# A change to a kernel

A Trainium2 kernel in raw Bass. Each change is traced through the code before it is run; then its result is given, and at the end why.

## The inputs

From the reference program:

~~~python
D_MODEL = 1024
BATCH = 1
SEQ = 256
DEPTH = 2
HEAD_DIM = 64
ATT_HEADS = D_MODEL // HEAD_DIM
ATT_WIDTH = ATT_HEADS * HEAD_DIM
ROT_DIM = HEAD_DIM // 4
ROPE_THETA = 500000.0
DILATED_PATTERNS = ((128, 1), (512, 4), (2048, 16))
MAX_REACH = 2048
Q_BLOCK = 128
SSM_WIDTH = D_MODEL // 2
SSM_GROUP = 16
SSM_GROUPS = SSM_WIDTH // SSM_GROUP
SSM_STATE = 64
POOL_WIDTH = 2 * D_MODEL
POOL_WINDOWS = (2, 4, 8, 16)
POOL_GROUP = POOL_WIDTH // len(POOL_WINDOWS)
EVEN_IN = 4 * ATT_WIDTH + 2 * SSM_WIDTH
EVEN_OUT = ATT_WIDTH + SSM_WIDTH
ODD_IN = 2 * POOL_WIDTH
N_EVEN = (DEPTH + 1) // 2
N_ODD = DEPTH // 2
RMS_EPS = 1e-6
RET_HEAD_DIM = 128
RET_WIDTH = D_MODEL // 2
RET_HEADS = RET_WIDTH // RET_HEAD_DIM
HGRN_HEAD_DIM = 128
HGRN_WIDTH = D_MODEL - RET_WIDTH
HGRN_HEADS = HGRN_WIDTH // HGRN_HEAD_DIM
MIX_WIDTH = RET_WIDTH + HGRN_WIDTH
IN_WIDTHS = [RET_WIDTH] * 4 + [HGRN_WIDTH] * 5
IN_COLS = sum(IN_WIDTHS)
RET_CHUNK = 128
HGRN_CHUNK = 64
ROPE_BASE = 10000.0
def setup_inputs(seed=0):
    out = dict(first_inputs(seed))
    for name, value in second_inputs(seed + 1).items():
        if name != "x":
            out[name + "_2"] = value
    return out
def setup_inputs(seed=0):
    import zlib
    import numpy as np
    out = dict(_drawn_inputs(seed))
    spreads = {}
    factors = {'ssm_a_re': 8.0,
     'ssm_glu_b': 5.917,
     'norm1_g_2': 2.822,
     'ret_norm_g_2': 6.363,
     'hgrn_norm_g_2': 6.573,
     'lower_bounds_2': 8.0,
     'norm2_g_2': 4.292,
     'final_norm_g_2': 2.832}
    for name, (base, spread) in spreads.items():
        noise = np.random.default_rng([zlib.crc32(name.encode()), seed]).standard_normal(out[name].shape)
        drawn = base * np.exp(spread * noise) if base else spread * noise
        out[name] = __import__('jax').numpy.asarray(drawn.astype(out[name].dtype))
    for name, factor in factors.items():
        out[name] = (out[name] * factor).astype(out[name].dtype)
    return out
~~~

## The kernel

This version passes the check below. Parts that the changes do not touch are left out, as marked.

~~~python
from contextlib import ExitStack
import math
from itertools import product
import numpy as np
import concourse.bass as bass
from concourse import mybir
F32 = mybir.dt.float32
F32R = mybir.dt.float32r
U8 = mybir.dt.uint8
ALU = mybir.AluOpType
ACT = mybir.ActivationFunctionType
X = mybir.AxisListType.X
P = 128
S = 256
D = 1024
NT = S // P
DC = D // P
# ... lines 18 to 25 left out
RH, RD = 4, 128
# ... lines 27 to 29 left out
RING = 6
EXTRA, EXTRA_AT = 4, 3584
# ... lines 32 to 44 left out
VEC = {}
# ... lines 46 to 53 left out
CON = {}
# ... lines 55 to 66 left out
    mult = (d <= 128).astype(float) + ((d % 4 == 0) & (d <= 512)) + ((d % 16 == 0) & (d <= 2048))
# ... lines 68 to 107 left out
        self.eng, self.sem, self.n = eng, sem, 0
# ... lines 109 to 116 left out
def build(nc, a, out):
    with ExitStack() as ctx:
        def sb(name, shape, dt=F32):
            return ctx.enter_context(nc.sbuf_tensor(name, shape, dt))
        def sem(name):
            return ctx.enter_context(nc.semaphore(name))
        WORK = 17920
        BOARD = WORK + DC * S
        shared = [("ring", [P, RING, SLOT]), ("xs", [P, NT, D]), ("board", [P, BOARD])]
        with ExitStack() as names:
            ring, xs, board = [names.enter_context(nc.sbuf_tensor(n, shape, F32)) for n, shape in shared]
        ring_r, xs_r, board_r = [sb(n + "_parts", shape, F32R) for n, shape in shared]
        work, work_r = board[:, 0:WORK], board_r[:, 0:WORK]
        xT, xT_r = [b[:, WORK:BOARD].rearrange("p (c s) -> p c s", c=DC) for b in (board, board_r)]
# ... lines 131 to 139 left out
        DP = [ctx.enter_context(nc.psum_tensor(f"dense{i}", [P, 2, 512], F32)) for i in range(2)]
        WB = [ctx.enter_context(nc.psum_tensor(f"bank{i}", [P, 512], F32)) for i in range(4)]
        def vc(name, c=None):
            lo, hi = VEC[name]
            return vec[:, lo:hi] if c is None else vec[:, lo + c:lo + c + 1]
        def cn(name):
            lo, hi = CON[name]
# ... lines 147 to 268 left out
        units = []
# ... lines 270 to 274 left out
        for lo in (4096, 0, 512, 1024, 1536, 2048, 2560, 4608, None, 3072, 3584):
            units.append(by_columns(a["ssm_glu_w"][0], SSM_W, 0, 512) if lo is None else by_columns(wi, D, lo, 512))
        for k0 in (8, 0, 4):
            units.append(by_rows(a["even_w_out"][0], k0, 4))
        for n in (3, 0, 1, 2, 4, 5, 6, 7):
            units.append(by_columns(a["odd_w_in"][0], D, 512 * n, 512))
        for g in range(4):
            units.append(by_columns(a["pool_w"][0][g], 512, 0, 512))
        for k in range(4):
            units.append(by_rows(a["odd_w_out"][0], 4 * k, 4))
        FIRST2, OUT2, MOE = [], [], []
        for l in range(2):
            FIRST2.append(len(units))
            for lo in (0, 2048, 2560, 3072, 3584, 512, 1024, 4096, 1536):
                units.append(by_columns(a["w_in_2"][l], D, lo, 512))
            OUT2.append(len(units))
            for k in (1, 0):
                units.append(by_rows(a["w_out_2"][l], 4 * k, 4))
            MOE.append(len(units))
            units += [None] * (6 * NE)
        TURNS = (NE - HEAD_E) // TURN_E
        landed = [sem(f"landed{i}") for i in range(RING + EXTRA)]
        unit_done = sem("unit_done")
        WHOLE = (FIRST2[1],)
        SPLIT = [u for u in range(1, len(units)) if units[u] and u not in WHOLE]
        LAST_X = 10
        user, place, high_place, slot_no, count_in, loads = [], [], [], [], [], [0] * (RING + EXTRA + 1)
        extras = []
        for u in range(len(units)):
            extra = [extra_slot(u - m) for m in MOE if 0 <= u - m < 6 * NE and extra_slot(u - m) is not None]
            two = u in SPLIT and 2 * units[u][1] * units[u][2] > SLOT
# ... lines 306 to 310 left out
        def ring_slot(t):
            turn = (t - SWITCH) % RING
            return t % (RING - 1) if t < SWITCH else RING - 1 if turn == RING - 1 else (SWITCH + turn) % (RING - 1)
        for u in range(len(units)):
            slot_no.append(RING + extras[u][0] if extras[u] else ring_slot(place[u]))
            loads[slot_no[u]] += 1
            count_in.append(loads[slot_no[u]])
# ... lines 318 to 324 stand in the diff
            return LAST_X + 1 if t == SWITCH + RING - 1 else user[t - RING] + 1
        def slot_of(u, parts=None):
            _, k, n = units[u]
            of = lambda mem, t, at=0: mem[:, ring_slot(t), at:at + k * n].rearrange("p (k n) -> p k n", k=k)
            if not parts:
                return of(ring, place[u])
            return of(ring_r, high_place[u], SLOT // 2 if high_place[u] == place[u] else 0), of(ring_r, place[u])
        def slot_mem(s):
            return ring[:, s, :] if s < RING else board[:, EXTRA_AT + (s - RING) * SLOT:EXTRA_AT + (s - RING + 1) * SLOT]
        hi_done = sem("hi_done")
        hi_half = sem("hi_half")
        lo_done = sem("lo_done")
        mix_lo_done = sem("mix_lo_done")
        g_hi_done = sem("g_hi_done")
        x_hi_done = sem("x_hi_done")
        x_lo_done = sem("x_lo_done")
        gs_lo_done = sem("gs_lo_done")
        yg_hi_done = sem("yg_hi_done")
        yg_lo_done = sem("yg_lo_done")
        g_lo_done = sem("g_lo_done")
        still_set = sem("still_set")
# ... lines 346 to 351 stand in the diff
        cmat_in = sem("cmat_in")
        pool_in = sem("pool_in")
        row_in = sem("row_in")
        act_own, dve_own, pool_own = sem("act_own"), sem("dve_own"), sem("pool_own")
        x_ready = sem("x_ready")
        x_half = sem("x_half")
        std_ready = sem("std_ready")
# ... lines 359 to 366 left out
        xt_ps = sem("xt_ps")
        xT_ready = sem("xT_ready")
# ... lines 369 to 467 left out
        def _(sp):
            sp.dma_start(vec[:], a["vectors"]).then_inc(vec_in, 16)
            for i in range(NT):
                sp.dma_start(x[:, i, :], a["x"][0][i * P:(i + 1) * P, :]).then_inc(x_in[i], 16)
            sp.dma_start(con[:, 0:P], a["constants"][:, 0:P]).then_inc(small_in, 16)
            src, _, _ = units[0]
            for k, landed_half in ((0, first_half), (4, landed[slot_no[0]])):
                sp.dma_start(slot_of(0)[:, k:k + 4], src[:, k:k + 4]).then_inc(landed_half, 16)
            def load(u):
                src, k, n = units[u]
# ... lines 478 to 484 stand in the diff
            for l in range(2):
                for u in range(FIRST2[l], OUT2[l]):
                    load(u)
                halves = [a[n][l].rearrange("e (p k) n -> e p k n", k=DC) for n in ("w_gate_2", "w_up_2")]
                down = a["w_down_2"][l].rearrange("e (z p r) n -> e p z r n", z=2, r=4)
                def load_moe(e, j, turn=None):
                    u = MOE[l] + j
                    s = slot_no[u]
                    if turn is not None:
                        sp.wait_ge(unit_done, turn * (6 * TURN_E) + (u - WHEEL + 1))
                    elif j > HALVED:
                        sp.wait_ge(unit_done, u - (WHEEL if j - HALVED > WHEEL else WHEEL + 2) + 1)
                    elif s >= RING:
                        if s == RING:
                            sp.wait_ge(gm_sb, 4 * (l + 1))
                        sp.wait_ge(*((unit_done, OUT2[l] + 1), (rp_ps, RH * (l + 1)), (ho_ps, l + 1), (lg_ps, l + 1))[s - RING])
                    else:
                        sp.wait_ge(unit_done, free_at(place[u]))
                    j = j % 6
                    if j < 4:
                        src = halves[j % 2][bass.ds(e, 1), :, 4 * (j // 2):4 * (j // 2) + 4, :]
                        src, dst = src.rearrange("o p k n -> (o p) k n"), slot_mem(s).rearrange("p (k n) -> p k n", k=4)
                    elif turn is None and e == NE - 1 and j == 5:
                        for n in range(4):
                            src = down[e, :, 1, n, :]
                            dst = slot_mem(s)[:, n * FF:(n + 1) * FF]
                            sp.dma_start(dst, src).then_inc(tail_in[n - 1] if n else landed[s], 16)
                        return
                    else:
                        src = down[bass.ds(e, 1), :, j - 4, :, :].rearrange("o p r n -> (o p) r n")
                        dst = slot_mem(s).rearrange("p (r n) -> p r n", r=4)
                    sp.dma_start(dst, src).then_inc(landed[s], 16)
                load_moe(0, 2)
                for u in range(OUT2[l], MOE[l]):
                    load(u)
                load_moe(0, 3)
                for j in range(6 * (HEAD_E + TURN_E)):
                    if j not in (2, 3, HALVED):
                        load_moe(j // 6, j)
                    if j in (1, ONCE):
                        sp.wait_ge(*((rot_done, 8 * (l + 1)) if j == 1 else (lg_exp, 2 * (l + 1))))
                        n = int(j == ONCE)
                        sp.dma_start(half_mem[n], down[HALVED // 6, :, 0, 2 * n:2 * n + 2, :].rearrange("p b n -> p (b n)")).then_inc(half_in[n], 16)
                with sp.Fori(1, TURNS) as turn:
# ... lines 529 to 532 left out
            for i in range(NT):
                for b in range(2):
                    half = slice(512 * b, 512 * b + 512)
                    sp.wait_ge(final_done, 2 * i + b + 1)
                    sp.dma_start(out[i * P:(i + 1) * P, half], xs[:, i, half]).then_inc(out_sent, 16)
            sp.wait_ge(out_sent, 16 * 2 * NT)
        @block.gpsimd
        def _(gp):
# ... lines 541 to 545 left out
            lo, hi = VEC["ssm_d"]
            for i in range(SL):
                gp.dma_start(skip[32 * i:32 * i + 32, :].rearrange("p (j c) -> p j c", j=4),
                             a["vectors"][:, lo:hi].rearrange("(j m) c -> m j c", j=4)).then_inc(skip_in, 16)
            gp.wait_ge(xt_ps, 4)
            gp.wait_ge(landed[slot_no[1]], 16)
            gp.dma_start(cmat, a["ssm_c"].rearrange("p (f t m) -> p f t m", f=2, t=SSM_TILES)).then_inc(cmat_in, 16)
            gp.wait_ge(rest_in, 16)
            for w, t in enumerate((q_tok, k_tok)):
                gp.wait_ge(dense_out, 3 + 2 * w)
                hv = t.rearrange("p i (h c) -> p i h c", c=HD)
                for i in range(NT):
# ... lines 558 to 565 left out
                    g.tensor_tensor(x1, t4[0], t4[1], ALU.subtract).then_inc(rope_done, 1)
                    g.tensor_tensor(x2, t4[2], t4[3], ALU.add).then_inc(rope_done, 1)
                    gp.wait_ge(rope_done, 4 * w + 2 * i + 2)
            for n in range(HEADS // 2):
# ... lines 570 to 574 left out
                if n == 3:
# ... lines 576 to 578 left out
                    g.tensor_tensor(gs_lo, gsT, gs_hi.bitcast(F32), ALU.subtract).then_inc(gs_lo_done, 1)
# ... lines 580 to 585 left out
            for l in range(2):
                for w, t in enumerate((rq_tok, rk_tok)):
                    gp.wait_ge(dense_out, 26 + 11 * l + (1, 8)[w])
                    hv = t.rearrange("p i (h c) -> p i h c", c=RD)
                    for i in range(NT):
# ... lines 591 to 598 left out
                        g.tensor_tensor(x1, t4[0], t4[1], ALU.subtract).then_inc(rot_done, 1)
# ... lines 600 to 614 left out
        def _(act):
# ... lines 616 to 643 left out
            def gain_high(i, at):
                for half in range(2):
                    c = slice(4 * half, 4 * half + 4)
                    act.wait_ge(gained, 2 * (at + i) + half + 1)
                    s.activation(xT_r[:, c, i * P:(i + 1) * P], xs[:].rearrange("p i (c s) -> p c i s", c=DC)[:, c, i, :],
                                 ACT.Copy).then_inc(gain_hi, 1)
            def tok_out(u, dst, lo, scale=1.0, d=None):
                act.wait_ge(unit_done, u + 1)
                s.activation(dst[:, :, lo:lo + 512], DP[u % 2 if d is None else d][:], ACT.Copy, scale=scale).then_inc(dense_out, 1)
# ... lines 653 to 671 left out
            act.wait_ge(xT_ready, 4)
            s.activation(x0_hi, xT[:], ACT.Copy).then_inc(x_hi_done, 1)
            for k in range(2):
                act.wait_ge(bmat_ps, 1)
                s.activation(bmat[:, 8 * k:8 * k + 8].rearrange("p t f m -> p (t f m)"), WB[k][:], ACT.Copy).then_inc(bmat_sb, 1)
# ... lines 677 to 680 left out
            def blocks_in(j):
                act.wait_ge(u_ps, 1)
                s.activation(u_blocks.rearrange("p (c j) b -> p j c b", j=4)[:, j],
                             WB[j][:, 0:S].rearrange("p (c b) -> p c b", c=4), ACT.Copy).then_inc(u_sb, 1)
            def bpow_transposed(k):
                act.wait_ge(bt_ps, k + 1)
                both = bass.AP(tensor=cs.tensor, offset=B_AT + 2 * k * P, ap=[[BOARD, P], [2048, 2], [P, 2], [1, P]])
                s.activation(both, WB[2 + k % 2][:].rearrange("p (f t n) -> p f t n", f=2, t=2), ACT.Copy).then_inc(bt_sb, 1)
# ... lines 689 to 692 left out
            def tokens_out(i):
                act.wait_ge(yt_ps, 1)
                s.activation(yg.rearrange("p c (b i) -> p i c b", i=SL)[:, i],
                             WB[i][:, 0:S].rearrange("p (c b) -> p c b", c=4), ACT.Copy).then_inc(yg_ready, 1)
# ... lines 697 to 704 left out
            def high_part(u):
                act.wait_ge(landed[slot_no[u]], 16 * count_in[u])
                if high_place[u] > place[u] and free_at(high_place[u]):
                    act.wait_ge(unit_done, free_at(high_place[u]))
                s.activation(slot_of(u, True)[0], slot_of(u), ACT.Copy).then_inc(hi_done, 1)
            def high_half(u, half):
                if half == 0:
                    act.wait_ge(landed[slot_no[u]], 16 * count_in[u])
# ... lines 713 to 719 stand in the diff
            act.wait_ge(unit_done, 1)
            s.activation(u_steps, DP[0][:].rearrange("p z (c b i) -> p (z c) i b", c=2, i=SL), ACT.Copy).then_inc(dense_out, 1)
            high_part(2)
            for j in range(4):
                blocks_in(j)
            high_part(3)
            for k in range(SSM_TILES // 2):
                bpow_transposed(k)
            tok_out(1, q_tok, 0, HD ** -0.5)
            high_part(4)
# ... lines 730 to 732 left out
            high_part(5)
            act.wait_ge(drive_ps, 4)
            tok_out(3, k_tok, 0)
            high_part(6)
# ... lines 737 to 739 left out
            high_part(7)
# ... lines 741 to 746 left out
            high_part(8)
            for b in range(8):
                act.wait_ge(qk_ps, b + 1)
                dst = (qT if b < 4 else kT)[:, 2 * (b % 4):2 * (b % 4) + 2, :]
                s.activation(dst, WB[b % 4][:].rearrange("p (c s) -> p c s", c=2), ACT.Copy).then_inc(qk_sb, 1)
                if b == 4:
                    s.activation(yg_hi, yg, ACT.Copy).then_inc(yg_hi_done, 1)
                if b == 5:
                    high_part(9)
# ... lines 756 to 758 left out
            high_part(10)
            act.wait_ge(unit_done, 9)
            for c in range(4):
                s.activation(sg[:, c, :], DP[0][:, c // 2, (c % 2) * S:(c % 2 + 1) * S], ACT.Sigmoid,
# ... lines 763 to 776 left out
            def pool_high(g):
                act.wait_ge(mixed, g + 1)
                s.activation(mix_hi[:, 4 * g:4 * g + 4, :], u_rows[g % 2][:, :, PAD:PAD + S], ACT.Copy).then_inc(mix_sb, 1)
# ... lines 780 to 782 left out
            for b in range(2):
                act.wait_ge(mix_ps, b + 1)
                s.activation(mix_hi[:, 12 + 2 * b:14 + 2 * b, :], WB[b][:].rearrange("p (c s) -> p c s", c=2),
                             ACT.Copy).then_inc(mix_sb, 1)
# ... lines 787 to 803 left out
            for g, more in enumerate(((24, 25), (26,), (27,), ())):
# ... lines 805 to 807 left out
                s.activation(g_hi[:, 4 * g:4 * g + 4, :], gT[:, 4 * g:4 * g + 4, :], ACT.Copy).then_inc(g_hi_done, 1)
# ... lines 809 to 826 left out
            for l in range(2):
                u = FIRST2[l]
                if l:
                    high_part(u + 1)
                    for i in range(NT):
                        for half in range(2):
                            c = slice(4 * half, 4 * half + 4)
                            act.wait_ge(full_ready, 2 * i + half + 1)
                            s.activation(xT_r[:, c, i * P:(i + 1) * P], xs[:].rearrange("p i (c s) -> p c i s", c=DC)[:, c, i, :],
                                         ACT.Copy).then_inc(full_hi, 1)
# ... lines 837 to 846 left out
                def mixed_keys(n):
# ... lines 848 to 852 left out
                    s.activation(kmix[n % 2].rearrange("p (m r n) -> p m r n", r=2, n=half),
                                 bass.AP(tensor=q2.tensor, offset=K2_AT, ap=dims), ACT.Copy).then_inc(km_ready, 1)
                def plain(n):
# ... lines 856 to 858 left out
                    for tl in range(NT):
                        src = WB[2 * (n % 2) + tl][:].rearrange("p (h t) -> p h t", h=RH)
                        if n in (0, LEVELS):
                            s.activation((cross if n else pairs)[:, tl], src, ACT.Copy).then_inc(lv_plain, 1)
                            continue
                        half = 1 << (n - 1)
                        for at in range(0, P, half):
                            rows, other = slice(at, at + half), slice(at ^ half, (at ^ half) + half)
# ... lines 867 to 890 left out
                for w, t in enumerate((rqT, rkT)):
                    act.wait_ge(rt_ps, 2 * l + w + 1)
                    for b in range(2):
                        s.activation(t[:, 2 * b:2 * b + 2, :], WB[b][:].rearrange("p (c s) -> p c s", c=2),
                                     ACT.Copy).then_inc(rt_sb, 1)
# ... lines 896 to 915 left out
                with act.Fori(0, NE) as e:
# ... lines 917 to 919 left out
                    s.activation(wselT, WB[1][:, 256:512].rearrange("p (i s) -> p i s", i=NT), ACT.Copy).then_inc(gt_sb, 1)
                    act.wait_ge(ht_ps, e + (NE * l + 1))
                    s.activation(hidT, WB[2][:, 0:256].rearrange("p (b c) -> p b c", b=2), ACT.Copy).then_inc(ht_sb, 1)
# ... lines 923 to 927 left out
        def _(dve):
# ... lines 929 to 932 left out
            count = {"std": 0, "xt": 0, "hi": 0}
            def inverse(i):
                count["std"] += 1
                dve.wait_ge(std_ready, count["std"])
# ... lines 937 to 942 left out
            def gain_out(i, name):
                for half in range(2):
                    count["xt"] += 1
                    dve.wait_ge(xt_ps, count["xt"])
                    g = vc(name)[:, 4 * half:4 * half + 4].unsqueeze(2).to_broadcast([P, 4, P])
                    tt(xT[:, 4 * half:4 * half + 4, i * P:(i + 1) * P],
                       WB[2 * i + half][:].rearrange("p (c s) -> p c s", c=4), g, ALU.mult).then_inc(xT_ready, 1)
            def gain_rows(i, name):
                for half in range(2):
                    count["xt"] += 1
                    dve.wait_ge(xt_ps, count["xt"])
# ... lines 954 to 957 left out
            def gain_low(i, low):
                for half in range(2):
                    count["hi"] += 1
                    dve.wait_ge(gain_hi, count["hi"])
                    c = slice(4 * half, 4 * half + 4)
                    tt(low[:, c, i, :], xs[:].rearrange("p i (c s) -> p c i s", c=DC)[:, c, i, :],
                       xT_r[:, c, i * P:(i + 1) * P].bitcast(F32), ALU.subtract).then_inc(xT_ready, 1)
# ... lines 965 to 1012 left out
            tt(sm(9), sm(0), sm(11), ALU.subtract).then_inc(tiny_v, 1)
# ... lines 1014 to 1030 left out
            def states(c):
                here = slice(4 * SB * c, 4 * SB * (c + 1))
# ... lines 1033 to 1045 left out
                own.link(tt(by_cos[:, 1, :], st[:, 1, :], by_sin[:, 0, :], ALU.subtract))
# ... lines 1047 to 1052 left out
                tt(st[:, 0, :], by_cos[:, 0, :], by_sin[:, 1, :], ALU.subtract).then_inc(state_ready, 1)
                tt(st[:, 1, :], by_cos[:, 1, :], by_sin[:, 0, :], ALU.add).then_inc(state_ready, 1)
                dve.wait_ge(state_ready, 2 * c + 2)
            def low_part(u, quarter=None):
                if u in SECOND and quarter < 2:
                    dve.wait_ge(hi_half, SECOND.index(u) + 1)
                else:
                    dve.wait_ge(hi_done, SPLIT.index(u) + 1)
                hi, lo = slot_of(u, True)
                if quarter is None:
                    tt(lo, slot_of(u), hi.bitcast(F32), ALU.subtract).then_inc(lo_done, 1)
                    return
                k = slice(units[u][1] * quarter // 4, units[u][1] * (quarter + 1) // 4)
                tt(lo[:, k], slot_of(u)[:, k], hi[:, k].bitcast(F32), ALU.subtract).then_inc(lo_done, 1)
            dve.wait_ge(x_hi_done, 1)
            tt(x0_lo, xT[:].rearrange("p c (i s) -> p c i s", i=NT),
               x0_hi.bitcast(F32).rearrange("p c (i s) -> p c i s", i=NT), ALU.subtract).then_inc(x_lo_done, 1)
# ... lines 1070 to 1078 stand in the diff
            v.memset(stat[:, 7, 0:1], 0.0).then_inc(bpow_ready, 1)
            own.go(ts(sm(1), sm(3), -1.0, None, ALU.add))
            own.go(tt(sm(10), vc("a_re"), vc("a_re"), ALU.mult))
            own.link(tt(sm(11), vc("a_im"), vc("a_im"), ALU.mult))
            own.link(tt(sm(10), sm(10), sm(11), ALU.add))
            own.link(v.reciprocal(sm(10), sm(10)))
            own.go(tt(sm(11), sm(1), vc("a_re"), ALU.mult))
# ... lines 1086 to 1089 left out
            own.link(tt(sm(13), sm(13), sm(14), ALU.subtract))
# ... lines 1091 to 1095 left out
            own.go(tt(z[:, 0], by_re[:, 0], by_im[:, 1], ALU.subtract))
            own.link(stt(z[:, 1], by_im[:, 0], -1.0, by_re[:, 1], ALU.mult, ALU.subtract))
            low_part(3)
            for d in range(1, SL):
# ... lines 1100 to 1102 left out
                own.link(tt(z[:, 1], by_re[:, 1], by_im[:, 0], ALU.subtract))
# ... lines 1104 to 1122 left out
            tt(cs[:, 1, :], cs[:, 1, :], nearest[1], ALU.subtract).then_inc(frac_ready, 1)
            own.settle()
            tt(cs[:, 0, :], cs[:, 0, :], nearest[0], ALU.subtract).then_inc(frac_ready, 1)
# ... lines 1126 to 1144 left out
            tt(yg_lo, yg.rearrange("p c (i s) -> p c i s", i=NT), yg_hi.bitcast(F32).rearrange("p c (i s) -> p c i s", i=NT),
               ALU.subtract).then_inc(yg_lo_done, 1)
            low_part(9)
            am = cn("attmask")
            def gated_heads(b):
# ... lines 1150 to 1153 left out
                tt(m0_lo[:, both, :], attT[:, both, :], m0_hi[:, both, :].bitcast(F32), ALU.subtract).then_inc(at_sb, 1)
# ... lines 1155 to 1203 left out
            def pool(g):
# ... lines 1205 to 1207 left out
                src = u_g
                for k in range(g + 1):
                    dst = sums[k % 2]
                    own.link(tt(dst[:, :, here], src[:, :, here], src[:, :, PAD - (1 << k):PAD + S - (1 << k)], ALU.add))
                    src = dst
                first = src[:, :, PAD:PAD + 8]
                own.link(tt(first, first, cn("pool_fix")[:, 8 * g:8 * g + 8].unsqueeze(1).to_broadcast([P, 4, 8]), ALU.mult))
                stt(u_g[:, :, here], src[:, :, here], 1.0 / w, u_g[:, :, here], ALU.mult, ALU.subtract).then_inc(mixed, 1)
            def pool_low(g):
                dve.wait_ge(mix_sb, 3 + g)
                c = slice(4 * g, 4 * g + 4)
                tt(mix_lo[:, c, :], u_rows[g % 2][:, :, PAD:PAD + S], mix_hi[:, c, :].bitcast(F32),
                   ALU.subtract).then_inc(mix_lo_done, 1)
# ... lines 1221 to 1244 left out
            for g, more in enumerate(((24, 25), (), (26,), ())):
# ... lines 1246 to 1254 left out
                tt(g_lo[:, c, :], gT[:, c, :], g_hi[:, c, :].bitcast(F32), ALU.subtract).then_inc(g_lo_done, 1)
# ... lines 1256 to 1272 left out
            tt(lbt[:, 0, :], vc("lb1"), vc("lb0"), ALU.subtract).then_inc(lb_diff, 1)
            v.memset(ones[:], 1.0).then_inc(zero_set, 1)
            dve.wait_ge(masks_in, 16)
            for l in range(2):
# ... lines 1277 to 1294 left out
                def pick(n):
                    dve.wait_ge(lv_ps, 9 * l + n + 1)
                    for tl in range(NT):
                        src = WB[2 * (n % 2) + tl][:].rearrange("p (h t) -> p h t", h=RH)
                        m = masks[:, n:n + 1, :].to_broadcast([P, RH, P])
                        v.copy_predicated(pairs[:, tl], m, src).then_inc(lv_sb, 1)
# ... lines 1301 to 1308 left out
                def lengthen_keys(n):
                    if n <= LEVELS:
                        _, _, kv, by = operands(n)
# ... lines 1312 to 1317 left out
                for n in range(2, LEVELS + 1):
                    dve.wait_ge(lv_ps, 9 * l + n)
                    dve.wait_ge(lv_ready, LV * l + 2 * n)
                    qv, by, _, _ = operands(n)
# ... lines 1322 to 1347 left out
                def merge(k):
                    gain, gate = ((f"ret_{l}", rgT), (f"hgrn_{l}", hgT))[k]
                    for b in range(2):
# ... lines 1351 to 1357 left out
                        tt(m_lo[:, both, :], mT[:, both, :], m_hi[:, both, :].bitcast(F32), ALU.subtract).then_inc(gm_sb, 1)
# ... lines 1359 to 1368 left out
                def add_half(i, b):
                    half = slice(512 * b, 512 * b + 512)
                    tt(x[:, i, half], x[:, i, half], DP[i][:, b, :], ALU.add).then_inc((x_half, x_ready)[b], 1)
# ... lines 1372 to 1377 left out
                tt(zeros, con[:, 0:512], con[:, 0:512], ALU.subtract).then_inc(zero_set, 1)
# ... lines 1379 to 1441 left out
                for i in range(NT):
                    for b in range(2):
                        dve.wait_ge(*((sc_y, NE * (l + 1)) if i + b else (sc_first, l + 1)))
                        tt(x[:, i, 512 * b:512 * b + 512].rearrange("p (r n) -> p r n", r=2),
                           x[:, i, 512 * b:512 * b + 512].rearrange("p (r n) -> p r n", r=2),
                           DP[b][:, :, 256 * i:256 * i + 256], ALU.add).then_inc(x_ready, 1)
                if l == 0:
                    rows_of = lambda c, i: xs[:].rearrange("p i (c s) -> p c i s", c=DC)[:, c, i, :]
                    for i in range(NT):
                        dve.wait_ge(x_ready, 8 + 2 * i)
                        normalise(i)
                        for half in range(2):
                            count["xt"] += 1
                            dve.wait_ge(xt_ps, count["xt"])
# ... lines 1456 to 1460 left out
                    for i in range(NT):
                        for half in range(2):
                            c = slice(4 * half, 4 * half + 4)
                            dve.wait_ge(full_hi, 2 * i + half + 1)
                            tt(x_lo2[:, c, i, :], rows_of(c, i), xT_r[:, c, i * P:(i + 1) * P].bitcast(F32),
                               ALU.subtract).then_inc(xT_ready, 1)
# ... lines 1467 to 1476 left out
        def _(pe):
            mm, tr = nc.tensor.matmul, nc.tensor.transpose
            def arrived(u):
                if u in SPLIT:
                    pe.wait_ge(lo_done, vector_lows(u))
                else:
                    pe.wait_ge(landed[slot_no[u]], 16 * count_in[u])
# ... lines 1484 to 1508 left out
            def opening_unit(u, low, d, hi_at):
                w = slot_of(u, True)
                arrived(u)
                for i in range(NT):
                    busy(d[:, i, :], ((5, 7), (0, 4))[hi_at // 4][i])
                    rows = slice(i * P, (i + 1) * P)
# ... lines 1515 to 1527 left out
            def t_unit(u, act_T, d, slots=()):
# ... lines 1529 to 1531 left out
                for c in range(4):
                    ahead(slots, c)
                    for k in range(nk):
# ... lines 1535 to 1540 left out
                        last = mm(d[:, c // 2, (c % 2) * S:(c % 2 + 1) * S], w[:, k, c * P:(c + 1) * P],
                                  act_T[:, k, :], start=k == 0, stop=k == nk - 1)
                last.then_inc(unit_done, 1)
            def rows_unit(u, act_T, first, last_unit, slots=(), late=(), tiles=(0, 1), halfway=None, done=True):
                w = slot_of(u, u in SPLIT)
                arrived(u)
                for at, i in enumerate(tiles):
                    for n in range(2):
                        ahead(slots, 2 * at + n)
                        for k in range(4):
# ... lines 1551 to 1554 left out
                            if u in SPLIT:
                                last = products(DP[i][:, n, :], [t[k][:, i * P:(i + 1) * P] for t in act_T],
# ... lines 1557 to 1559 left out
                            last = mm(DP[i][:, n, :], act_T[k][:, i * P:(i + 1) * P], w[:, k, 512 * n:512 * n + 512],
# ... lines 1561 to 1567 left out
            count = {"xs": 0, "xT": 0, "full": 0}
            def transpose_x(i):
                transpose_rows(xs, i)
            def transpose_rows(rows, i):
                for half in range(2):
                    if rows is xs:
                        count["xs"] += 1
                        pe.wait_ge(xs_ready, count["xs"])
                    for c in range(4):
                        last = tr(WB[2 * i + half][:, c * P:(c + 1) * P],
                                  rows[:, i, (4 * half + c) * P:(4 * half + c + 1) * P], ident)
                    last.then_inc(xt_ps, 1)
            def tile_in_xT():
                count["xT"] += 2
                pe.wait_ge(xT_ready, count["xT"])
            pe.wait_ge(still_set, 1)
            busy(WB[0][:], 16, rtmp[:, 0:P])
# ... lines 1585 to 1592 stand in the diff
                for c in range(4):
                    for f in range(2):
                        last = tr(WB[c // 2][:].rearrange("p (c j f m) -> p c f j m", c=2, j=4, f=2)[:, c % 2, f], b_rows[:, c, f, :],
                                  ident)
                last.then_inc(bmat_ps, 1)
            def blocks(_):
                pe.wait_ge(dense_out, 1)
                pe.wait_ge(bmat_sb, 2)
                for i in range(SL):
                    for j in range(4):
                        r = slice(32 * j, 32 * j + 32)
                        last = mm(WB[j][32 * i:32 * i + 32, 0:S].rearrange("p (c b) -> p c b", c=4), ident[r, r],
# ... lines 1605 to 1616 left out
            def within_blocks(c):
# ... lines 1618 to 1624 left out
                for t in tiles_of(c):
                    o = WB[2 + c % 2][:, P * (t % 4):P * (t % 4) + P]
                    for i in range(1, SL):
                        mm(o[32 * i:32 * i + 32, 0:32 * i], bmat[:, t, 0, :], cn("none")[:, 0:32 * i], start=True, stop=True)
                    for f in range(2):
                        for i in range(SL):
                            last = mm(o[32 * i:32 * i + 32, 32 * i:P], bmat[:, t, f, :], cpow[f][:, t, 0:P - 32 * i],
                                      start=f == 0, stop=f == 1, skip_group_check=True)
# ... lines 1633 to 1643 left out
            def outputs(c):
# ... lines 1645 to 1650 left out
                for t in tiles_of(c):
                    o, at = WB[2 + c % 2][:, SB * (t % 4):SB * (t % 4) + SB], SB * (t % 4)
                    mm(o, within[t], u_blocks[:, t, :], start=True, stop=False, skip_group_check=True)
                    for f in range(2):
                        last = mm(o[:, 1:SB], cpow[f][:, t, :], state[c % 2][:, f, at:at + SB - 1], start=False, stop=f == 1,
                                  skip_group_check=True)
                last.then_inc(y_ps, 1)
            def by_token(_):
                pe.wait_ge(yb_sb, 4)
                pe.wait_ge(drive_used, 4)
                for j in range(4):
                    for i in range(SL):
                        r = slice(32 * i, 32 * i + 32)
                        last = mm(WB[i][32 * j:32 * j + 32, 0:S].rearrange("p (c b) -> p c b", c=4), ident[r, r],
# ... lines 1665 to 1667 left out
            def qk_transposes(b):
                src = q_tok if b < 4 else k_tok
# ... lines 1670 to 1674 left out
                for c in range(2):
                    for i in range(NT):
                        ch = 2 * (b % 4) + c
                        last = tr(WB[b % 4][:, (2 * c + i) * P:(2 * c + i + 1) * P], src[:, i, ch * P:(ch + 1) * P], ident)
                last.then_inc(qk_ps, 1)
            def scores(n):
# ... lines 1681 to 1684 left out
                for q, cols, keys in ((slice(0, P), slice(0, P), slice(0, P)), (slice(P, S), slice(P, 3 * P), slice(0, S))):
                    for h in range(2):
                        r = slice(64 * h, 64 * h + 64)
                        last = mm(WB[h][:, cols], qT[r, n, q], kT[r, n, keys], start=True, stop=True)
# ... lines 1689 to 1697 left out
            def values(n):
                pe.wait_ge(et_sb, 2 * n + 2)
                for i, j, k, start, stop in ((0, 0, 0, True, True), (1, 0, 1, True, False), (1, 1, 2, False, True)):
                    for h in range(2):
                        r, at = slice(64 * h, 64 * h + 64), (2 * n + h) * HD
                        last = mm(WB[2 + i][r, 3 * P:4 * P], v_tok[:, j, at:at + HD], escT[:, h, k, :], start=start, stop=stop,
                                  skip_group_check=True)
                last.then_inc(pv_done, 1)
            PAIR_STEP = {"S": scores, "T": turned, "O": values}
            def pair_slots(m):
                return [[at(PAIR_STEP[w[0]], int(w[1:])) for w in PAIR_STEPS.get(4 * (m - 8) + c, "").split()] for c in range(4)]
            def at(step, n):
# ... lines 1710 to 1723 stand in the diff
                    pe.wait_ge(dense_out, read_out[m - 2])
                if m < 7:
                    slots = [[at(SSM_STEP[w[0]], int(w[1:] or 0)) for w in SSM_STEPS.get(4 * (m - 1) + c, "").split()]
                             for c in range(4)]
                    if m == 1:
                        pe.wait_ge(x_lo_done, 1)
                    token_unit(m, (x0_hi, x0_lo), DP[m % 2], slots)
                elif m == 7:
                    t_unit(m, (x0_hi, x0_lo), DP[m % 2], [[at(qk_transposes, 2 * c), at(qk_transposes, 2 * c + 1)] for c in range(4)])
                else:
                    if m == 8:
                        pe.wait_ge(yg_lo_done, 1)
                    t_unit(m, (yg_hi, yg_lo) if m == 8 else (x0_hi, x0_lo), DP[m % 2], pair_slots(m))
# ... lines 1737 to 1747 left out
            def pooled(_):
                pe.wait_ge(dense_out, 16 + 1)
                for b in range(2):
                    for c in range(2):
                        ch = slice((2 * b + c) * P, (2 * b + c + 1) * P)
                        o = WB[b][:, c * S:(c + 1) * S]
                        mm(o, u_tok[:, 0, ch], poolm[:, 0:S], start=True, stop=False)
                        last = mm(o[:, P:S], u_tok[:, 1, ch], poolm[:, S:3 * P], start=False, stop=True)
                    last.then_inc(mix_ps, 1)
            for g in range(4):
# ... lines 1758 to 1761 left out
                if g == 0:
                    opening_unit(14, x_lo, DP[0], 0)
                else:
                    t_unit(14 + g, (xT_r, x_lo), DP[g % 2], [[], [at(pooled, 3)], [], []] if g == 1 else ())
            for g in range(4):
                pe.wait_ge(dense_out, 16 + 4 + g - 1)
                t_unit(18 + g, (xT_r, x_lo), DP[g % 2])
# ... lines 1769 to 1786 left out
            for l in range(2):
                u, DO = FIRST2[l], 26 + 11 * l
                def full_rows():
                    count["full"] += 2
                    pe.wait_ge(full_ready, count["full"])
                def full_half():
                    count["full"] += 1
                    pe.wait_ge(full_ready, count["full"])
# ... lines 1795 to 1876 left out
                def logits(i, half):
                    count["xT"] += 1
                    pe.wait_ge(xT_ready, count["xT"])
# ... lines 1880 to 1954 left out
                def expert(e, j0, turn=None, more=True):
                    one = e + (NE * l + 1)
                    def in_place(j):
                        s = slot_no[MOE[l] + j0 + j]
                        had = 16 * count_in[MOE[l] + j0 + j]
                        pe.wait_ge(landed[s], had if turn is None else turn * (16 * (6 * TURN_E // WHEEL)) + had)
# ... lines 1961 to 1985 left out
                    for j in range(2):
                        halves = turn is None and j0 + 4 + j == HALVED
                        w = None if halves else in_place(4 + j)
                        for qq in range(2):
                            for b in range(2):
# ... lines 1991 to 1995 left out
                                for r in range(4):
                                    at = (0 if halves else qq * 2 * FF) + b * FF + 256 * r
                                    last = mm(WB[3][32 * r:32 * r + 32, 0:256], hidT[:, b, 32 * q:32 * q + 32],
                                              (half_mem[qq] if halves else w)[:, at:at + 256], start=q == 0 and b == 0, stop=q == 3 and b == 1,
                                              skip_group_check=True)
# ... lines 2001 to 2005 left out
                    for i, r in product(range(NT), range(4)) if more else ((i, r) for r, i in product(range(4), range(NT))):
                        rows = slice(32 * r, 32 * r + 32)
# ... lines 2008 to 2065 left out
~~~

## The check

Each version is built for the chip and then run in the instruction-level simulator with its race detector on. The run must end, and the outputs must be finite and agree with the reference within bounds. A version can fail by a data race, a semaphore race, a deadlock, NaN or inf, wrong values, a read of memory that it has not written, or a refusal by the build. The simulator fills memory that was never written with NaN and refuses most reads of bytes that still belong to an earlier tile.

## Change 1, to the kernel above

~~~diff
--- before.py
+++ after.py
@@ -318,7 +318,7 @@
         SECOND = [15, FIRST2[0], FIRST2[0] + 1]
         QUARTERED = SECOND + [FIRST2[l] + n for l in range(2) for n in (6, 7)]
         def vector_lows(u):
-            return sum(4 if v in QUARTERED else 1 for v in SPLIT if v <= u)
+            return sum(4 if v in QUARTERED else 2 if v == 1 else 1 for v in SPLIT if v <= u)
         def free_at(t):
             if t < SWITCH + RING - 1:
                 return user[t - (RING - 1)] + 1 if t >= RING - 1 else None
@@ -346,6 +346,8 @@
         small_in = sem("small_in")
         rest_in = sem("rest_in")
         first_half = sem("first_half")
+        unit1_half = sem("unit1_half")
+        hi_first = sem("hi_first")
         x_in = [sem(f"x_in{i}") for i in range(NT)]
         vec_in = sem("vec_in")
         bmat_in = sem("bmat_in")
@@ -478,7 +480,9 @@
                 if free_at(place[u]):
                     sp.wait_ge(unit_done, free_at(place[u]))
                 sp.dma_start(slot_of(u), src).then_inc(landed[slot_no[u]], 16)
-            load(1)
+            src, _, _ = units[1]
+            for k, landed_half in ((0, unit1_half), (4, landed[slot_no[1]])):
+                sp.dma_start(slot_of(1)[:, k:k + 4], src[:, k:k + 4]).then_inc(landed_half, 16)
             sp.dma_start(con[:, P:NCON], a["constants"][:, P:NCON]).then_inc(rest_in, 16)
             for u in range(2, FIRST2[0]):
                 load(u)
@@ -713,7 +717,10 @@
                     act.wait_ge(unit_done, free_at(high_place[u]))
                 k = slice(4 * half, 4 * half + 4)
                 s.activation(slot_of(u, True)[0][:, k], slot_of(u)[:, k], ACT.Copy).then_inc((hi_half, hi_done)[half], 1)
-            high_part(1)
+            for half in range(2):
+                act.wait_ge(*((landed[slot_no[1]], 16) if half else (unit1_half, 16)))
+                k = slice(4 * half, 4 * half + 4)
+                s.activation(slot_of(1, True)[0][:, k], slot_of(1)[:, k], ACT.Copy).then_inc((hi_first, hi_done)[half], 1)
             act.dma_start(masks[:].rearrange("p l n -> p (l n)"), a["pair_masks"]).then_inc(masks_in, 16)
             for l in range(2):
                 act.dma_start(wr[:, l], a["w_router_2"][l].rearrange("(k p) e -> p k e", p=P)).then_inc(router_in, 16)
@@ -1070,9 +1077,15 @@
             dve.wait_ge(bmat_sb, 2)
             z = bmat.rearrange("p t f m -> p f t m")
             for i in reversed(range(SL)):
+                if i == 2:
+                    hi, lo = slot_of(1, True)
+                    for half in range(2):
+                        dve.wait_ge(*((hi_done, 1) if half else (hi_first, 1)))
+                        k = slice(4 * half, 4 * half + 4)
+                        tt(lo[:, k], slot_of(1)[:, k], hi[:, k].bitcast(F32), ALU.subtract).then_inc(lo_done, 1)
                 times(z, sm(3), sm(4))
-                if i in (1, 2):
-                    low_part(3 - i)
+                if i == 1:
+                    low_part(2)
                 z = pair(B_AT + 32 * i)
                 own.go(tt(z[:, 0], by_re[:, 0], by_im[:, 1], ALU.subtract))
                 own.link(tt(z[:, 1], by_re[:, 1], by_im[:, 0], ALU.add))
@@ -1585,8 +1598,6 @@
             pe.wait_ge(small_in, 16)
             for i in range(NT):
                 transpose_x(i)
-            tile_in_xT()
-            tile_in_xT()
             tiles_of = lambda c: range(4 * c, 4 * c + 4)
             def b_transposes(_):
                 pe.wait_ge(bmat_in, 16)
@@ -1710,14 +1721,24 @@
                 return lambda: step(n)
             read_out = (1, 2, 3, 4, 5, 6, 7, 8, 12, 13, 14)
             w = slot_of(0)
-            for half in range(2):
-                pe.wait_ge(*((landed[slot_no[0]], 16) if half else (first_half, 16)))
+            pe.wait_ge(first_half, 16)
+            for i in range(NT):
+                count["xT"] += 2
+                pe.wait_ge(xT_ready, count["xT"] - 1)
+                rows = slice(i * P, (i + 1) * P)
                 for c in range(4):
-                    if half == 0 and c == 1:
-                        b_transposes(0)
-                    for k in range(4 * half, 4 * half + 4):
-                        last = mm(DP[0][:, c // 2, (c % 2) * S:(c % 2 + 1) * S], w[:, k, c * P:(c + 1) * P], xT[:, k, :],
-                                  start=k == 0 and c % 2 == 0, stop=k == DC - 1, skip_group_check=True)
+                    for k in range(4):
+                        mm(DP[0][:, c // 2, (c % 2) * S + i * P:(c % 2) * S + (i + 1) * P], w[:, k, c * P:(c + 1) * P], xT[:, k, rows],
+                           start=k == 0 and c % 2 == 0 and i == 0, stop=False, skip_group_check=True)
+                if i == 0:
+                    pe.wait_ge(xT_ready, count["xT"])
+                    b_transposes(0)
+            pe.wait_ge(xT_ready, count["xT"])
+            pe.wait_ge(landed[slot_no[0]], 16)
+            for c in range(4):
+                for k in range(4, DC):
+                    last = mm(DP[0][:, c // 2, (c % 2) * S:(c % 2 + 1) * S], w[:, k, c * P:(c + 1) * P], xT[:, k, :],
+                              start=False, stop=k == DC - 1, skip_group_check=True)
             last.then_inc(unit_done, 1)
             for m in range(1, 11):
                 if m > 1:
~~~

### Trace

1. The hunks in the diff's order.
   - `vector_lows`: unit 1 now counts 2 on `lo_done`.
   - Two new semaphores, `unit1_half` and `hi_first`.
   - SP: `load(1)` becomes two DMAs, k blocks 0..3 on `unit1_half` and 4..7 on `landed[slot_no[1]]`.
   - ACT: `high_part(1)` becomes two copies, the first on `hi_first` and the second on `hi_done`.
   - DVE: at `i == 2` two subtractions for unit 1 stand before `times`; at `i == 1` `low_part(2)` stays.
   - PE: the two `tile_in_xT()` calls go.
   - PE: unit 0 is reordered by token tile; banks DP[0] 0 and 1, with `b_transposes` on WB[0] and WB[1] in the middle.

2. Counts on `lo_done`. SPLIT begins at unit 1, and 1 is not in QUARTERED (15, FIRST2 and later). `vector_lows(1)` = 2 and `vector_lows(2)` = 3. DVE emits two increments for unit 1 at i=2 and one for unit 2 at i=1, so the totals are 2 and 3. Every later unit is shifted by one on both sides. PE's `arrived(u)` takes its number from `vector_lows(u)`, so it follows. Other waits on `lo_done`, if any, are in left-out lines.

3. Does the split load drop a wait that `load(1)` had? `load` waits only `if free_at(place[u])`, and `free_at(t)` is None for t below RING-1 = 5. The function that fills `place` is left out, but unit 1 is the second unit and, as EXTRA_AT + 4 slots up to BOARD suggests, SLOT is 4096 words. Unit 1 has 8*512 = 4096 words and its doubled size exceeds SLOT, so it takes two early places, below 5. No wait was emitted before. The unit's source is `by_columns(wi, D, 0, 512)`, the same form as unit 0, whose `src[:, k:k + 4]` slice is already used. The two destinations are [P, 4, 512] each, disjoint.

4. Is `landed[slot_no[1]]` still 16 for unit 1? Only the second DMA adds to it, by 16; `loads` counts one per unit, so `count_in` and all later `16 * count_in[u]` values hold. The Trainium skill's DMA page says that only the full 16 means the data landed and warns against two DMAs in flight on one semaphore; here each half has its own, and `wait_ge(unit1_half, 16)` is a full count. GpSimd's `wait_ge(landed[slot_no[1]], 16)` now counts the second half's DMA, but what it then issues is a load of `cmat` from DRAM, not a read of unit 1's slot.

5. ACT copies. Half 0: waits `unit1_half` 16, reads k 0..3 of the slot and writes k 0..3 of the high place. Half 1: waits `landed` 16 and does k 4..7. Together they cover all 8 blocks. The dropped `free_at(high_place)` wait is None for an early place. `hi_done` grows by one for unit 1, and `SPLIT.index(2)+1` = 2 is met by `high_part(2)`.

6. DVE subtractions. `slot_of(1, True)` gives the high view and the in-place low view. Half 0 waits `hi_first` 1, half 1 waits `hi_done` 1. Half 0's write to k 0..3 meets the DMA and ACT read of k 4..7: disjoint bytes. It meets ACT's read of its own blocks: closed by `hi_first`. Operands are SBUF with the form of `low_part`. PE's wait for `lo_done` 2 covers both subtractions, and through DVE's waits both ACT copies.

7. Does moving the subtractions ahead of `times` break the `own` chain? With SL = 4, i runs 3, 2, 1, 0. At i=2 the previous z pair was closed by `own.link`, and the inserted instructions touch only the ring. After `times`, the removed `low_part(1)` at i=2 might have been a needed gap before `own.go(tt(z[:, 0], by_re...))`. Trips i=3 and i=0 have no such gap in the passing code and run the same pair of lines on the same buffers, so `times` must end settled by itself; its body is left out. Nothing closes on more than that, and it is a small risk.

8. Could DVE stall ACT in a cycle? ACT reaches unit 1's copies after the `bmat` copies; they wait only on SP's DMAs, issued right after unit 0's with no condition. DVE waits `bmat_sb` 2 first, then `hi_first`, `hi_done`. DVE's stop has moved ahead by one `times`, whose visible increments are only its own. No cycle appears.

9. PE, tile i=0. Count goes to 2; the wait is `xT_ready` 1. `gain_out(0)` half 0 wrote xT chunks 0..3, columns 0..127: exactly `xT[:, k, rows]` for k 0..3. `w[:, k]` for k 0..3 is closed by `first_half` 16. DVE may meanwhile write chunks 4..7 of these columns: disjoint. DVE reads WB[1] while PE writes DP[0]: other banks.

10. `b_transposes(0)` writes WB[0] and WB[1], which `gain_out(0)` reads. Was the removed `tile_in_xT` pair guarding this? The new `pe.wait_ge(xT_ready, 2)` stands directly before it, and value 2 means both reads of WB[0] and WB[1] are complete. `gain_out(1)` reads WB[2] and WB[3], which are not touched. Its other waits, `bmat_in` and `small_in`, remain. ACT's copies out of WB[0] and WB[1] still follow `bmat_ps`.

11. PE, tile i=1. Count 4, wait 3: chunks 0..3 of columns 128..255. Then waits 4 and `landed[slot_no[0]]` 16 precede k 4..7 over all 256 columns. The final count is 4, as after the two removed calls, so later `xT_ready` waits agree. All these increments come from DVE in order, so no wait has two possible sources.

12. Accumulation bits in DP[0]. Start is set at i=0, k=0 for c=0 (bank 0) and c=2 (bank 1). By the PSUM page such a matmul clears the bits of the whole 2 KiB bank. Bank 0: c=0 writes columns 0..127, then k 1..3 add; c=1 finds 256..383 clear and overwrites at k=0. In i=1, c=0 finds 128..255 clear and overwrites, and c=1 does so for 384..511. No second start falls in either bank. Last trip: c=3, k=7, columns 256..511 of bank 1 add on set bits. Each output gets eight products once.

13. Name clashes. PE's new `rows`, `i` and ACT's and DVE's `k`, `half`, `hi`, `lo` are rebound at function level; the printed helpers that use such names bind their own. `last` is set by the final loop before `last.then_inc(unit_done, 1)`, still one increment. ACT's `u_steps` waits that.

14. Weighing. No printed line yields a race, a short count or a lost start. The riskiest new access is `b_transposes(0)` overwriting WB[0] and WB[1] before the second tile is gained; `pe.wait_ge(xT_ready, count["xT"])` at 2 closes it. What remains is left-out code that might use `lo_done` by a fixed number or lean on the old order. The forecast is a pass.

Verdict before the run: it passes the check (chance of passing: 88 in 100).

### Result

The version passed the check.

## Why change 1 passed

A near version failed with a data race:

~~~text
PsumBankConflict: PSUM bank conflict (core 0): PE WRITE(bank1) and the earlier DVE READ(bank1) both use PSUM bank 5, partitions 0-31, and nothing orders them: the earlier instruction is DVE instruction #25 and engine PE is only synchronized with DVE instructions through #24.
Prior Instruction I-1603 : DVE TensorTensor wait:S[xt_ps]>=2 out=[dt.float32@board_set+18944:[[19968, 128], [256, 4], [1, 128]]] in=[dt.float32@bank1_set:[[512, 128], [1, 512]], dt.float32@vec_set+4:[[160, 128], [1, 4], [0, 128]]] op=AluOpType.mult  update:S[xT_ready]++1
[cut]
~~~

From that version to this one:

~~~diff
--- before.py
+++ after.py
@@ -1732,4 +1732,5 @@
                            start=k == 0 and c % 2 == 0 and i == 0, stop=False, skip_group_check=True)
                 if i == 0:
+                    pe.wait_ge(xT_ready, count["xT"])
                     b_transposes(0)
             pe.wait_ge(xT_ready, count["xT"])
~~~

The weak place is `b_transposes(0)`. It writes `WB[c // 2]`, that is `WB[0]` and `WB[1]`, which `gain_out` reads for token tile 0. The earlier kernel waited for `xT_ready` 4 through two `tile_in_xT()` calls before any of this. The change removes them and starts the products on a wait for 1, which covers only the read of `WB[0]`.

In the near version that wait for 1 was the last `xT_ready` wait before the transposes. Its message names a PE write of bank1 against DVE instruction #25, with PE synchronized only through #24. Instruction I-1603 waits `xt_ps` >= 2, reads bank1 and writes board at 18944 = 17920 + 1024, so it is half 1 of tile 0, the second increment of `xT_ready`. The PE write is the `c` = 2, 3 transposes, the only printed writes of `WB[1]` between the waits for 1 and 3.

The added `pe.wait_ge(xT_ready, count["xT"])`, with the count at 2, makes both reads complete first. The message gives the rule: two engines on one PSUM bank and the same 32-partition quadrant (here bank 5, partitions 0-31) need an order. The Trainium skill's page "PSUM — Partial Sum Buffer" says the hardware does not arbitrate such a collision but raises an error; no run on a chip is shown. Tile 1 is read from `WB[2]` and `WB[3]`, which the transposes do not touch.

The trace in hindsight. The forecast was right. Step 10 decided it: it asked whether the removed pair guarded `WB[0]` and `WB[1]` and closed it with the wait for 2, the very line the near version lacks. Recounted: `lo_done` 2 then 3; SLOT from 3584 + 4 × 4096 = 19968 = BOARD; starts only at `c` = 0 and 2 of the first tile.

Steps 3 and 5 rested on the left-out filling of `place`, and steps 7 and 8 on the left-out body of `times`. The pass settles those doubts, and the one about other `lo_done` waits, for the simulator only.

To carry over. When one full wait is split into partial waits so that matmuls start sooner, check every later write to the PSUM banks whose readers the full wait covered, and find the count that includes the last of those reads.
